# A change to a kernel

A Trainium2 kernel in raw Bass. Each change is traced through the code before it is run; then its result is given, and at the end why.

## The inputs

From the reference program:

~~~python
D_MODEL = 1024
BATCH = 1
SEQ = 2048
DEPTH = 2
DEC_BATCH = 1
DEC_SEQ = 32
PAST_LEN = 2048
CHUNK = 64
Q_BLOCK = 128
HEAD_DIM = 64
D_MIX = D_MODEL
A_WIDTH = D_MIX // 2
A_HEADS = A_WIDTH // HEAD_DIM
A_KV_HEADS = A_HEADS // 4
A_GROUP = A_HEADS // A_KV_HEADS
IDX_HEADS = A_HEADS
IDX_DIM = HEAD_DIM
IDX_W_SCALE = (IDX_HEADS * IDX_DIM) ** -0.5
TOPK_MAX = 256
B_WIDTH = D_MIX // 4
B_HEADS = B_WIDTH // HEAD_DIM
C_WIDTH = D_MIX // 4
C_HEADS = C_WIDTH // HEAD_DIM
ROPE_THETA = 10000.0
EPS = 1e-6
_SIZES = (A_WIDTH, A_KV_HEADS * HEAD_DIM, A_KV_HEADS * HEAD_DIM, A_WIDTH,
          IDX_HEADS * IDX_DIM, IDX_DIM, IDX_HEADS,
          B_WIDTH, B_WIDTH, B_WIDTH, B_WIDTH,
          C_WIDTH, C_WIDTH, C_WIDTH, C_WIDTH)
SPLIT_IDX = tuple(int(s) for s in np.cumsum(_SIZES)[:-1])
N_IN = int(sum(_SIZES))
kernel_name = 'hymba_dsa_hgrn2_retention_stream_step'
_drawn_inputs = setup_inputs
def setup_inputs(seed: int = 0) -> dict:
    key = jax.random.key(seed)
    ks = jax.random.split(key, 16)
    nrm = jax.random.normal
    f32 = jnp.float32
    return {
        'x_prompt': nrm(ks[0], (BATCH, SEQ, D_MODEL), f32),
        'x_sample': nrm(ks[1], (DEC_BATCH, DEC_SEQ, D_MODEL), f32),
        'cache_k': nrm(ks[2], (DEPTH, DEC_BATCH, PAST_LEN, A_KV_HEADS, HEAD_DIM), f32),
        'cache_v': nrm(ks[3], (DEPTH, DEC_BATCH, PAST_LEN, A_KV_HEADS, HEAD_DIM), f32),
        'cache_idx_k': nrm(ks[4], (DEPTH, DEC_BATCH, PAST_LEN, IDX_DIM), f32),
        'state_hgrn': 0.5 * nrm(ks[5], (DEPTH, DEC_BATCH, B_HEADS, HEAD_DIM, HEAD_DIM), f32),
        'state_ret': 4.0 * nrm(ks[6], (DEPTH, DEC_BATCH, C_HEADS, HEAD_DIM, HEAD_DIM), f32),
        'norm_g': 1.0 + 0.02 * nrm(ks[7], (DEPTH, D_MODEL), f32),
        'w_in': nrm(ks[8], (DEPTH, D_MODEL, N_IN), f32) * (D_MODEL ** -0.5),
        'q_norm_g': 1.0 + 0.02 * nrm(ks[9], (DEPTH, HEAD_DIM), f32),
        'k_norm_g': 1.0 + 0.02 * nrm(ks[10], (DEPTH, HEAD_DIM), f32),
        'hgrn_lb_logits': 0.5 * nrm(ks[11], (DEPTH, B_WIDTH), f32),
        'hgrn_norm_g': 1.0 + 0.02 * nrm(ks[12], (DEPTH, HEAD_DIM), f32),
        'ret_norm_g': 1.0 + 0.02 * nrm(ks[13], (DEPTH, HEAD_DIM), f32),
        'w_out': nrm(ks[14], (DEPTH, D_MIX, D_MODEL), f32) * (D_MIX ** -0.5),
    }
def setup_inputs(seed=0):
    import zlib
    import numpy as np
    out = dict(_drawn_inputs(seed))
    spreads = {}
    factors = {'q_norm_g': 27.395, 'hgrn_norm_g': 7.044, 'ret_norm_g': 6.365}
    for name, (base, spread) in spreads.items():
        noise = np.random.default_rng([zlib.crc32(name.encode()), seed]).standard_normal(out[name].shape)
        drawn = base * np.exp(spread * noise) if base else spread * noise
        out[name] = __import__('jax').numpy.asarray(drawn.astype(out[name].dtype))
    for name, factor in factors.items():
        out[name] = (out[name] * factor).astype(out[name].dtype)
    return out
~~~

## The kernel

This version passes the check below. Parts that the changes do not touch are left out, as marked.

~~~python
from contextlib import ExitStack
import numpy as np
import concourse.bass as bass
from concourse import mybir
F32 = mybir.dt.float32
BF16 = mybir.dt.bfloat16
F16 = mybir.dt.float16
I32 = mybir.dt.int32
ALU = mybir.AluOpType
ACT = mybir.ActivationFunctionType
AX_X = mybir.AxisListType.X
P = 128
# ... lines 13 to 28 left out
GROUPS = [("bqf", 512), ("big", 512), ("cqk", 512), ("cvg", 512), ("iq", 512), ("kvi", 328), ("aq", 512), ("ag", 512)]
GI = {n: i for i, (n, _) in enumerate(GROUPS)}
GOFF = {n: sum(w for _, w in GROUPS[:i]) for i, (n, _) in enumerate(GROUPS)}
N_IN = sum(w for _, w in GROUPS)
NG = len(GROUPS)
PJ_BANKS = 4
AX_BANKS = 3
CHAINS = 2
PIECE = 512
# ... lines 38 to 47 left out
def build(nc, xin, cache_k, cache_v, cache_i, st_h, st_r, norm_g, w_in, q_g, k_g, lb_logits, h_g, r_g, w_out,
          c_rope, c_ident, c_causal, c_dmat, c_lrow, c_ksc, c_gt, c_bmask, c_pow,
          xs, k_p, v_p, ik_p, hg_p, rt_p, k_s, v_s, ik_s, hg_s, rt_s):
    DEPTH, D = w_in.shape[0], w_out.shape[3]
    DC = D // P
    SEQ = k_p.shape[1]
    TS = k_s.shape[1]
    PAST = cache_k.shape[2]
    NB = SEQ // P
    NPB = PAST // P
    K_P, K_S = min(256, SEQ // 4), min(256, (PAST + TS) // 4)
    NBLK = NB + 1
    def scratch(name, shape, dt=F32):
        return nc.dram_tensor(name, shape, dt, kind="Internal").ap()
    k16_d = scratch("k16_d", [2, P, SEQ + TS], F16)
    ik16_d = scratch("ik16_d", [2, P, SEQ + TS], F16)
    q16_d, iq16_d = scratch("q16_d", [NBLK, P, 8 * P], F16), scratch("iq16_d", [NBLK, P, 8 * P], F16)
    w16_d = scratch("w16_d", [2, P, DC * N_IN], F16)
    ones_d = scratch("ones_d", [1, PAST + TS], F16)
    iw_d, y_d = scratch("iw_d", [NBLK, P, 8]), scratch("y_d", [NBLK, P, D])
    def rows(b):
        return (b * P, P) if b < NB else (SEQ, TS)
    def rows_in(l, r0, T):
        return xs[l, r0:r0 + T, :] if l else xin[r0:r0 + T, :]
    BLOCKS = [1, 0, 3, 5, 7, 4, 6, 10, 12, 9, 11, 13, 14, 15, NB, 8, 2]
    FIRST_SEARCHED = [b for b in BLOCKS if (b == NB and PAST + TS > K_S) or (b < NB and (b + 1) * P > K_P)][:2]
# ... lines 74 to 91 stand in the diff
        a, b = KEY_PARTS[part]
        for half in range(2):
            dst, cols = prompt_keys(n, half), slice(a, b)
            if n == 2:
                go(dst[:, a:b], ik16_d[half, :, cols], f"kp{n}{part}")
                continue
            for r in range(2 - half):
                go(dst[r * HD:(r + 1) * HD, a:b], k16_d[half, n * HD:(n + 1) * HD, cols], f"kp{n}{part}")
        if n < 2 and part == 0:
# ... lines 101 to 111 stand in the diff
    def group_halves(g):
        n0, wd = DC * GOFF[GROUPS[g][0]], DC * GROUPS[g][1]
        return n0, wd, arena[:, n0:n0 + wd], arena[:, DC * N_IN + n0:DC * N_IN + n0 + wd]
    def load_group(go, g):
        n0, wd, hi, lo = group_halves(g)
        for half, dst in enumerate((hi, lo)):
            go(dst, w16_d[half, :, n0:n0 + wd], f"w_stage_in{g}")
    def recurrent_half(l, sem, attention_sem, old):
        splits = l == 0
        prepares = l + 1 < DEPTH
        with ExitStack() as ctx:
# ... lines 123 to 163 left out
            S2, R2 = sb("S2", [P, 2, P]), sb("R2", [P, 2, P])
# ... lines 165 to 181 left out
            w_hi_ok, w_lo_ok = sem("w_hi_ok"), [sem(f"w_lo_ok{g}") for g in range(NG)]
# ... lines 183 to 187 left out
            proj, act_read, dve_read = sem("proj"), sem("act_read"), sem("dve_read")
# ... lines 189 to 193 left out
            oh_ok, or_ok, sqo_ok, msoh, rsoh, sh_ok, yb_ok = (sem(n) for n in (
# ... lines 195 to 201 left out
            st_q, st_iq, st_ki, st_k, st_v, st_y, st_st = (sem(n) for n in (
# ... lines 203 to 244 left out
            def head_square(state, j):
                r = slice(HD * (j % 2), HD * (j % 2) + HD)
                return state[r, j // 2, r]
            def wait(eng, s, value):
                if isinstance(value, int) and value <= 0:
                    return
                eng.wait_ge(s, value)
            block = ctx.enter_context(nc.Block())
            @block.sync
            def _(sp):
# ... lines 255 to 257 left out
                def store_pairs(dst, b, T, hi, lo, done):
                    for half, src in enumerate((hi, lo)):
                        for kv in range(2):
                            sp.dma_start(dst[b, half * HD:(half + 1) * HD, kv * 4 * T:(kv + 1) * 4 * T],
                                         src[kv * HD:(kv + 1) * HD, :, 0:T]).then_inc(done, 16)
# ... lines 263 to 272 left out
                def store_next(k):
# ... lines 274 to 276 left out
                    for half in range(2):
                        src = flat[:, 512 * (2 + half):512 * (3 + half)].bitcast(F16)[:, 0:wd]
                        sp.dma_start(w16_d[half, :, n0:n0 + wd], src).then_inc(next_st, 16)
                    if k + 1 < PAIRS:
# ... lines 281 to 288 stand in the diff
                else:
                    load_constants()
                    for g in range(AHEAD, NG):
# ... lines 292 to 299 left out
                for b in range(NBLK):
                    if b >= 1 and prepares:
                        store_next(2 * b - 2)
                    if b >= 1:
                        sp.wait_ge(ql_ok, b)
                        store_pairs(q16_d, b - 1, P, qh, ql, st_q)
# ... lines 306 to 308 left out
                    if b == NB:
                        sp.wait_ge(sh_ok, 2 * NB)
                        for j in range(4):
                            sp.dma_start(hg_p[l, j, :, :], head_square(S2, j)).then_inc(st_st, 16)
                            sp.dma_start(rt_p[l, j, :, :], head_square(R2, j)).then_inc(st_st, 16)
                        sp.wait_ge(st_st, 8 * 16)
                        for j in range(4):
                            sp.dma_start(head_square(S2, j), st_h[l, j, :, :]).then_inc(states_in, 16)
                            sp.dma_start(head_square(R2, j), st_r[l, j, :, :]).then_inc(states_in, 16)
# ... lines 318 to 323 left out
                    sp.dma_start(y_d[b, 0:T, 512:768], yb[0:T, :]).then_inc(st_y, 16)
                    sp.wait_ge(av_ok, b + 1)
                    sp.dma_start(dst_v[l, o0:o0 + T, :], av[0:T, :]).then_inc(st_v, 16)
# ... lines 327 to 360 stand in the diff
                    if b == 0 and prepares:
# ... lines 362 to 372 stand in the diff
                store_pairs(q16_d, NB, TS, qh, ql, st_q)
                sp.wait_ge(st_st, 16 * 16)
                sp.wait_ge(st_q, 64 * NBLK)
                sp.wait_ge(st_iq, 64 * NBLK)
                sp.wait_ge(st_ki, 64 * NBLK)
                sp.wait_ge(st_k, 32 * NBLK)
                sp.wait_ge(st_v, 32 * NBLK)
# ... lines 380 to 383 left out
            def _(pe):
                mm = nc.tensor.matmul
                def transposes(dst, src, T):
                    for c, s in enumerate(src):
                        last = nc.tensor.transpose(dst[:, c, 0:T], s, ident[0:T, 0:T])
                    return last
                def x_transposes(t):
                    for bank, src in enumerate((xh, xl)):
                        pe.wait_ge(xh_ok if bank == 0 else xl_ok, t + 1)
                        wait(pe, kiT_c if bank == 0 else iql_ok, t)
                        for k in range(DC):
                            last = nc.tensor.transpose(trh[bank][:, k, :], src[:, k * P:(k + 1) * P], identh[:])
                        last.then_inc(xT_ok, 1)
                def project(t, T, par, n, c0=0, c1=DC):
                    g = GI[n]
# ... lines 399 to 423 left out
                    if c1 == DC:
                        last.then_inc(proj, 1)
                def block_of(t, T, par):
# ... lines 427 to 443 left out
                    wait(pe, sh_ok, 2 * t)
# ... lines 445 to 474 left out
                    pe.wait_ge(sh_ok, 2 * t + 1)
# ... lines 476 to 510 left out
            def _(act):
# ... lines 512 to 519 left out
                def next_high(t, par, u):
# ... lines 521 to 523 left out
                    for i in range(2):
                        c, src, hi, _ = next_chunk(t, par, u, i)
                        A(hi, src, ACT.Copy, scale=ng_next[:, c:c + 1]).then_inc(next_hi, 1)
# ... lines 527 to 535 left out
                def read_proj(t, n):
                    act.wait_ge(proj, t * NG + GI[n] + 1)
                def block_of(t, T, par):
# ... lines 539 to 583 left out
                    A(gc[0:T, :], pj["cvg"][0:T, 256:512], ACT.Tanh, scale=UNSCALE / 2).then_inc(act_read, 1)
# ... lines 585 to 597 left out
                    kvi = pj["kvi"]
                    wait(act, st_v, 32 * t)
                    A(av[0:T, :], kvi[0:T, 128:256], ACT.Copy, scale=UNSCALE)
                    A(iw[0:T, :], kvi[0:T, 320:328], ACT.Copy, scale=IDX_W_SCALE * UNSCALE).then_inc(av_ok, 1)
                    wait(act, msk, t)
                    A(sqk[0:T, :], kvi[0:T, 0:128], ACT.Square, scale=UNSCALE).then_inc(sqk_ok, 1)
# ... lines 604 to 609 left out
                    wait(act, st_iq, 64 * t)
# ... lines 611 to 617 left out
                    wait(act, st_ki, 64 * t)
# ... lines 619 to 624 left out
                def query_high(t, T):
                    act.wait_ge(aqT_ok, t + 1)
                    wait(act, st_q, 64 * t)
# ... lines 628 to 636 left out
                    with act.Fori(1, NB - 1, 2) as t:
                        block_of(t, P, 1)
                        block_of(t + 1, P, 0)
# ... lines 640 to 645 stand in the diff
                    pool.wait_ge(src_ok, value)
                    nc.gpsimd.tensor_tensor(out, in_, mhalf[0:in_.shape[0], 0:in_.shape[1]], ALU.pow).then_inc(done, 1)
# ... lines 648 to 657 stand in the diff
                    pool.sem_clear(used)
                block_of(0, P)
                if NB > 1:
# ... lines 661 to 664 left out
            def _(dve):
# ... lines 666 to 671 left out
                def rotate(step, t, T, src, dst, nh, read=(), done=()):
                    cos, sin = rope[0:T, t, 0:HALF], rope[0:T, t, HALF:HD]
                    s3 = src.rearrange("p (g d) -> p g d", d=HALF)
                    s4 = src.rearrange("p (h g d) -> p h g d", g=2, d=HALF)
# ... lines 676 to 685 left out
                def state_update(step, state, decay, done, value):
# ... lines 687 to 693 left out
                def block_of(t, T, par):
                    base = t * DVE_STEPS if isinstance(t, int) else dve.snap(t * DVE_STEPS)
                    n = [0]
                    def step(ins, done=None, value=None):
                        if done is not None:
                            ins.then_inc(done, 1)
                            dve.wait_ge(done, value)
# ... lines 701 to 706 left out
                    kind = 0 if T == P else 1
                    nw = T // WIN
                    pj = {g: PJ[GI[g] % PJ_BANKS] for g in GI}
                    def read_proj(g):
                        dve.wait_ge(proj, t * NG + GI[g] + 1)
# ... lines 712 to 768 left out
                    dve.wait_ge(act_read, t * len(ACT_G) + ACT_G["cvg"])
# ... lines 770 to 802 left out
                    kvi = pj["kvi"]
# ... lines 804 to 840 left out
                def next_low(t, par, u):
                    dve.wait_ge(next_hi, 4 * t - 2 + 2 * u)
                    for i in range(2):
                        c, src, hi, lo = next_chunk(t, par, u, i)
# ... lines 845 to 896 left out
    def attention_half(l, sem, recurrent_sem, old):
        with ExitStack() as ctx:
# ... lines 899 to 902 left out
            wo = [in_arena(at, DC * D).rearrange("p (c n) -> p c n", c=DC) for at in (41280, HALF_BYTES + 41344)]
            keys = [[[prompt_keys(n, half) for half in range(2)] for n in range(3)],
                    [[sb(f"key{n}{h}_s", [P, LS], F16) for h in ("h", "l")] for n in range(2)]
                    + [[in_arena(HALF_BYTES + 2 * LS * half, LS) for half in range(2)]]]
            va = [prompt_values(), sb("va_s", [P, NPB + 1, 2, HD + 1])]
            identb = sb("identb", [P, 4, P], BF16)
# ... lines 909 to 918 stand in the diff
            pt = sb("pt", [P, 3, 512])
            oT = sb("oT", [P, 2, 512])
            yTh, yTl = sb("yTh", [P, DC, P], F16), sb("yTl", [P, DC, P], F16)
# ... lines 922 to 924 left out
            qx = in_arena(HALF_BYTES + 57728, 2 * 8 * P).rearrange("p (u n) -> p u n", u=2)
            small = [{n: in_arena(61824 + 4 * (8 * i + k), 1, F32)
                      for k, n in enumerate("rng mid cnta dlt lo hi chi need".split())} for i in range(3)]
            stp = in_arena(HALF_BYTES + 61824, 3 * (NIT + 1), F32).rearrange("p (u n) -> p u n", u=3)
# ... lines 929 to 932 left out
            names = ("stg_in0 stg_in1 hi_ok lo_ok pair_ok b_vp b_vs kp00 kp01 kp10 kp11 kp20 kp21 b_ks b_const b_prep b_iq0 b_iq1 b_q0 b_q1 b_q2 "
# ... lines 934 to 936 left out
            seq = BLOCKS
# ... lines 938 to 942 left out
            def searched(j):
                _, W, K = keys_of(j)
# ... lines 945 to 949 left out
            def nth(j):
                return sum(searched(i) for i in range(j))
# ... lines 952 to 955 left out
            searches = [j for j in range(NBLK) if searched(j)]
# ... lines 957 to 973 left out
            items = [("w", n, h) for n in range(DC) for h in range(D // PIECE)]
            S_ITEM = len(items)
            items += [("s", n, h) for n in (2, 0, 1) for h in range(PAST // PIECE)]
            LO_ROWS = (HD, HD, P)
            def pair_of(i):
                kind, n, h = items[i]
                cols = slice(h * PIECE, (h + 1) * PIECE)
                if kind == "w":
                    return stg[i % 2], wo[0][:, n, cols], wo[1][:, n, cols], W_SCALE
                r = LO_ROWS[n]
                return stg[i % 2], keys[1][n][0][:, cols], keys[1][n][1][0:r, cols], 1.0
            def staged(i):
# ... lines 986 to 1000 stand in the diff
                for u, (n, part) in enumerate(((2, 0), (0, 0), (1, 0), (2, 1), (0, 1), (1, 1))):
                    job("SP", "load_key", n, part, (1000 if n == 2 else 2000) if part == 0 else 4500, -4 + u / 10 if part == 0 else -1.6 + u / 10)
                for n in range(len(items)):
                    free = [] if n < 2 else [("pair", n - 2 - S_ITEM, 0) if n - 2 >= S_ITEM else ("low_half", n - 2, 0)]
                    job("SP", "load_item", n, 0, 1600, -0.7 + n / 40 if n < S_ITEM else 1.0 + n / 10, *free)
                    if n < S_ITEM:
                        job("ACT", "high_half", n, 0, 600, 0.2 + 0.025 * n, ("load_item", n, 0))
                        job("DVE", "low_half", n, 0, 750, 0.2 + 0.025 * n, ("high_half", n, 0))
                    else:
                        job("POOL", "pair", n - S_ITEM, 0, 2400, 1.0 + n / 10, ("load_item", n, 0))
                job("SP", "load_v", 0, 0, 6000, -1.5)
                job("SP", "load_v", 1, 0, 7000, 1.5)
# ... lines 1013 to 1015 left out
                for j in range(NBLK):
                    T, W = queries(j), keys_of(j)[1]
                    c = keys_of(j)[0]
                    def key(n, end):
                        return [("pair", PAST // PIECE * (2, 0, 1).index(n) + min((end - 1) // PIECE, PAST // PIECE - 1), 0), ("load_new_keys", 0, 0)] if c else [("load_key", n, int(end > KEY_PARTS[0][1]))]
                    u = nth(j)
                    job("SP", "load_q", j, 0, 100, j - 2, *([("logits", j - 3, n_main(j - 3) - 1)] if j >= 3 else []))
# ... lines 1023 to 1025 left out
                    if searched(j):
                        n = n_idx(j)
                        two = [("accumulate", searches[u - 2], n_idx(searches[u - 2]) - 1)] if u >= 2 else []
                        job("SP", "load_idx", j, 0, 200, j - 4, *two)
# ... lines 1030 to 1067 left out
                    for i, (k0, kw, kv) in enumerate(steps(j)):
# ... lines 1069 to 1071 left out
                        job("ACT", "exp", j, i, 3.33 * T + 60, wish + 1e-5, ("logits", j, i),
                            *([("values",) + main[-3]] if len(main) >= 3 else []))
                        before_first = [("out_copy", j - (kv == 0), 1 - kv)] if k0 == 0 and (j or kv) else []
                        job("PE", "values", j, i, 7.0 * T + 60, j + (i + 1) / n, ("exp", j, i), ("load_v", c, 0), *before_first)
                        main.append((j, i))
                    for kv in range(2):
                        job("ACT", "out_copy", j, kv, 3.33 * T + 60, j + 0.5 * (kv + 1), ("values", j, (kv + 1) * n // 2 - 1),
# ... lines 1079 to 1085 left out
                            *([("project", j - 1, 1)] if j else []))
                        job("DVE", "y_low", j, h, 4.16 * T + 160, j + 1.3 + 0.1 * h, ("y_high", j, h))
                    for h in range(2):
                        job("PE", "project", j, h, 5300, j + 1.46 + 0.16 * h, ("residual", j, 0) if h else ("y_low", j, 1),
# ... lines 1090 to 1096 stand in the diff
                    for e in heads:
                        pick = None
                        for kind, jobs in heads[e].items():
                            if at[e, kind] == len(jobs):
                                continue
                            name, cost, wish, needs = jobs[at[e, kind]]
                            if name in uses_bank and len(banks) >= AX_BANKS:
                                needs = needs + (uses_bank[banks[-AX_BANKS]],)
                            if all(x in seen for x in needs):
                                start = max([clock[e]] + [seen[x] for x in needs])
                                if pick is None or (start, wish) < pick[:2]:
                                    pick = (start, wish, kind, name, cost)
# ... lines 1109 to 1112 left out
                    e, (start, _, kind, name, cost) = best
                    at[e, kind] += 1
                    clock[e] = start + cost
                    seen[name] = clock[e] + lag[e]
                    order[e].append(name)
                    if name in uses_bank:
                        banks.append(name)
                assert all(at[e, kind] == len(heads[e][kind]) for e, kind in at), [heads[e][kind][at[e, kind]] for e, kind in at if at[e, kind] < len(heads[e][kind])]
                return order, banks
            order, ax_uses = plan()
            ax_of = {use: u for u, use in enumerate(ax_uses)}
            def ax_bank(kind, j, k):
# ... lines 1125 to 1127 left out
            def _(sp):
                def go(d, src, name):
                    sp.dma_start(d, src).then_inc(s[name], 16)
                def twice(dst, src, name):
                    go(dst[0:HD], src, name)
                    go(dst[HD:P], src, name)
                def load_idx(j, _):
                    u = nth(j)
                    if u >= 2:
                        sp.wait_ge(s["idx_ok"], before(searches[u - 1], n_idx))
                        sp.wait_ge(s["acc_ok"], before(searches[u - 1], n_idx))
                    load_index_queries(go, u, seq[j])
                def load_q(j, _):
                    if j >= 3:
                        sp.wait_ge(s["qkt_ok"], before(j - 2, n_main))
                    load_queries(go, j)
                def load_qx(j, _):
# ... lines 1145 to 1147 left out
                    go(qx[0:HD, j % 2, 0:8 * T], q16_d[seq[j], 0:HD, 0:8 * T], f"b_qx{j % 2}")
                def load_y(j, _):
# ... lines 1150 to 1152 left out
                    go(yt[0:T, j % 2, :], y_d[seq[j], 0:T, :], f"b_y{j % 2}")
                def load_x(j, _):
# ... lines 1155 to 1157 left out
                    go(xr[0:T, j % 2, :], rows_in(l, r0, T), f"b_x{j % 2}")
                def store(j, _):
                    r0, T = rows(seq[j])
# ... lines 1161 to 1167 stand in the diff
                    kind, n, h = items[i]
                    name, buf = f"stg_in{i % 2}", stg[i % 2]
                    if i >= 2:
                        sp.wait_ge(*paired(i - 2))
                    cols = slice(h * PIECE, (h + 1) * PIECE)
                    if kind == "w":
                        go(buf, w_out[l, :, n, cols], name)
                        return
                    twice(buf, cache_i[l, :, cols] if n == 2 else cache_k[l, n * HD:(n + 1) * HD, cols], name)
                def key_columns(dst, n, half, cols, name):
                    if n == 2:
                        go(dst, ik16_d[half, :, cols], name)
                    elif half == 0:
                        twice(dst, k16_d[half, n * HD:(n + 1) * HD, cols], name)
                    else:
                        go(dst[0:HD], k16_d[half, n * HD:(n + 1) * HD, cols], name)
                def load_new_keys(_, __):
                    for n in range(3):
                        for half in range(2):
                            key_columns(keys[1][n][half][:, PAST:LS], n, half, slice(SEQ, SEQ + TS), "b_ks")
# ... lines 1188 to 1194 stand in the diff
                    def go_ahead(d, src, name):
                        sp.dma_start(d, src).then_inc(recurrent_sem(name), 16)
                    j0 = seq.index(0)
                    sp.wait_ge(s["pair_ok"], len(items) - S_ITEM)
                    sp.wait_ge(s["lo_ok"], S_ITEM)
                    sp.wait_ge(s[f"b_st{j0 % 2}"], 16 * (j0 // 2 + 1))
                    go_ahead(x_tile[:], xs[l + 1, 0:P, :], "x_in")
                    go_ahead(ng_tile[:], norm_g[l + 1, :, :], "gains")
                    sp.wait_ge(s["idx_ok"], before(NBLK, n_idx))
                    sp.wait_ge(s["acc_ok"], before(NBLK, n_idx))
                    for p in range(CHAINS):
                        sp.wait_ge(s[f"cnt_ok{p}"], NIT * sum(chain(j) == p for j in searches))
                    sp.wait_ge(s["mneg_ok"], max(j for j in searches if nth(j) % 3 < 2) + 1)
# ... lines 1208 to 1213 stand in the diff
                sp.wait_ge(s["b_st0"], 16 * ((NBLK + 1) // 2))
                sp.wait_ge(s["b_st1"], 16 * (NBLK // 2))
            @block.tensor
            def _(pe):
                mm = nc.tensor.matmul
                key_pairs_seen = []
                def key_pair(c, n, end):
                    for part in range(1 + (end > KEY_PARTS[0][1])):
                        if (c, n, part) in key_pairs_seen:
# ... lines 1223 to 1229 stand in the diff
                def take_bank(kind, j, k):
                    u = ax_of[kind, j, k]
                    if u >= AX_BANKS:
# ... lines 1233 to 1239 left out
                    return AX[u % AX_BANKS]
                def logits_by_query(j, k):
                    c = keys_of(j)[0]
# ... lines 1243 to 1249 stand in the diff
                def indexer(j, k):
                    c = keys_of(j)[0]
# ... lines 1252 to 1258 stand in the diff
                    mm(ps[0:T, 0:wd], q, keys[c][2][0][:, c0:c0 + wd], start=True, stop=False)
                    mm(ps[0:T, 0:wd], q, keys[c][2][1][:, c0:c0 + wd], start=False, stop=True).then_inc(s["idx_ok"], 1)
                def max_row(j, kv):
# ... lines 1262 to 1287 left out
                def values(j, i):
                    c = keys_of(j)[0]
                    T = queries(j)
                    k0, kw, kv = steps(j)[i]
                    n = before(j, n_main) + i + 1
                    if j == 0 and i == 0:
                        pe.wait_ge(s["b_vp"], 32)
                    if seq[j] == NB and i == 0:
                        pe.wait_ge(s["b_vs"], 64)
                    if k0 == 0 and (j or kv):
                        pe.wait_ge(s["oT_ok"], 2 * j + kv)
                    pe.wait_ge(s["exp_ok"], n)
                    mm(PV[0:HD + 1, 0:4 * T], va[c][0:kw, k0 // P, kv, :], pt[0:kw, (n - 1) % 3, 0:4 * T],
                       start=(k0 == 0), stop=(k0 + kw == keys_of(j)[1])).then_inc(s["pv_ok"], 1)
# ... lines 1302 to 1342 left out
            def _(act):
                A = nc.scalar.activation
                def high_half(i, _):
                    act.wait_ge(*staged(i))
                    src, hi, _, scale = pair_of(i)
                    A(hi, src, ACT.Copy, scale=scale).then_inc(s["hi_ok"], 1)
                def relu(j, k):
# ... lines 1350 to 1355 left out
                    A(rl[0:T, (n - 1) % 3, 0:wd], ax_bank("idx", j, k)[0:T, 0:wd], ACT.Relu).then_inc(s["relu_ok"], 1)
# ... lines 1357 to 1394 left out
            def _(pool):
# ... lines 1396 to 1403 left out
                for used in old:
                    pool.sem_clear(used)
                def pair(n, _):
                    i = S_ITEM + n
                    pool.wait_ge(*staged(i))
                    src, hi, lo, _ = pair_of(i)
                    G.tensor_copy(hi, src).then_inc(s["pair_hi"], 1)
                    pool.wait_ge(s["pair_hi"], n + 1)
                    r = LO_ROWS[items[i][1]]
                    G.tensor_tensor(lo, src[0:r], hi[0:r], ALU.subtract).then_inc(s["pair_ok"], 1)
# ... lines 1414 to 1422 left out
                def bisect(j, i):
                    _, W, K = keys_of(j)
# ... lines 1425 to 1438 left out
            def _(dve):
                V = nc.vector
                step = Steps(dve, s["b_step"])
                def low_half(i, _):
                    dve.wait_ge(s["hi_ok"], i + 1)
                    src, hi, lo, scale = pair_of(i)
# ... lines 1445 to 1494 left out
                                           op1=ALU.add).then_inc(s["res_ok"], 1)
                def accumulate(j, k):
                    T = queries(j)
# ... lines 1498 to 1504 stand in the diff
                    if h == 0:
                        V.tensor_scalar(o, src, w1, None, ALU.mult).then_inc(s["acc_ok"], 1)
                    else:
                        dve.wait_ge(s["acc_ok"], n - back)
                        V.scalar_tensor_tensor(out=o, in0=src, scalar=w1, in1=o, op0=ALU.mult,
                                               op1=ALU.add).then_inc(s["acc_ok"], 1)
                def bracket(j, _):
                    W, T = keys_of(j)[1], queries(j)
                    v = {n: t[0:T, :] for n, t in small[nth(j) % 3].items()}
                    dve.wait_ge(s["acc_ok"], before(j + 1, n_idx))
                    if nth(j) == 0:
                        dve.wait_ge(s["b_const"], 16)
                    step(V.tensor_reduce(v["rng"], sc[nth(j) % 3][0:T, 0:W], AX_X, ALU.max, apply_absolute_value=True))
                    step(V.tensor_scalar(v["rng"], v["rng"], 1e-30, 2.0, ALU.max, ALU.mult))
                    step(V.tensor_scalar(v["rng"].bitcast(I32), v["rng"].bitcast(I32), 0x7F800000, None, ALU.bitwise_and))
                    step(V.tensor_scalar(stp[0:T, nth(j) % 3, :], pw[0:T, :], v["rng"], None, ALU.mult))
                    if seq[j] < NB:
                        step(V.memset(sc[nth(j) % 3][0:CHUNK, W - CHUNK:W], -BIG))
                    V.memset(v["mid"], 0.0).then_inc(s["mid0_ok"], 1)
                def mask(j, part):
                    _, W, K = keys_of(j)
                    T = queries(j)
                    out = mneg[j % 3][0:T, 0:W]
                    if part == 0 and j >= 3:
                        dve.wait_ge(s["qkt_ok"], before(j - 2, n_main))
                    if not searched(j):
                        if part == 3:
# ... lines 1532 to 1556 left out
    with ExitStack() as whole:
# ... lines 1558 to 1604 left out
        sems = {"recurrent": {}, "attention": {}}
        def half_sem(half):
            def one(name):
                if name not in sems[half]:
                    sems[half][name] = sem(name)
                return sems[half][name]
            return one
        of_recurrent, of_attention = half_sem("recurrent"), half_sem("attention")
        for l in range(DEPTH):
            recurrent_half(l, of_recurrent, of_attention, list(sems["attention"].values()))
            attention_half(l, of_attention, of_recurrent, list(sems["recurrent"].values()))
        left = list(sems["attention"].values())
        with nc.Block() as block:
            @block.gpsimd
            def _(pool):
                for used in left[0::3]:
                    pool.sem_clear(used)
            @block.vector
            def _(dve):
                for used in left[1::3]:
                    dve.sem_clear(used)
            @block.scalar
            def _(act):
                for used in left[2::3]:
                    act.sem_clear(used)
def shape_constants(seq, past, ts):
    nb = seq // P
    half = HD // 2
# ... lines 1633 to 1651 left out
    for v, T in enumerate((P, ts)):
# ... lines 1653 to 1661 left out
    at, cols = 0, {}
# ... lines 1663 to 1708 left out
~~~

## The check

Each version is built for the chip and then run in the instruction-level simulator with its race detector on. The run must end, and the outputs must be finite and agree with the reference within bounds. A version can fail by a data race, a semaphore race, a deadlock, NaN or inf, wrong values, a read of memory that it has not written, or a refusal by the build. The simulator fills memory that was never written with NaN and refuses most reads of bytes that still belong to an earlier tile. The race detector takes semaphore waits and drains, with what follows from them, as order. Queue order serves between TensorE's matmuls and transposes, except in the row-tile case below; on another engine it does not order a compute instruction's write after an earlier compute instruction's read, whatever the distance. It also counts as data races, when nothing orders them, two engines on one PSUM bank and 32-partition quadrant, reads included; two matmuls from different row tiles of one tiling mode into one bank and quadrant; and two Pool instructions in which different Q7 cores both read or both write the same 16 partitions, the cores being counted from each operand's start partition. A wait on an engine's compute instruction covers its earlier compute instructions. Most reads of SBUF or PSUM bytes last written under another tensor's name are refused, padding included.

## Change 1, to the kernel above

~~~diff
--- before.py
+++ after.py
@@ -74,18 +74,18 @@
     KEY_PARTS = ((0, 512), (512, SEQ))
     LS = PAST + TS
     HALF_BYTES = 2 * DC * N_IN
-    AHEAD = 3
+    AHEAD = 2
     def in_arena(at, n, dt=F16):
         part = arena[:, at // 2:at // 2 + n * (1 if dt in (F16, BF16) else 2)]
         return part if dt == F16 else part.bitcast(dt)
     def prompt_keys(n, half):
-        return in_arena((HALF_BYTES + 24960, HALF_BYTES + 33152, 0)[n] + 2 * SEQ * half, SEQ)
+        return in_arena((HALF_BYTES + 16640, HALF_BYTES + 24832, 0)[n] + 2 * SEQ * half, SEQ)
     def index_queries():
         return in_arena(16512, 2 * 8 * P).rearrange("p (u n) -> p u n", u=2)
     def index_weights():
         return in_arena(20608, 2 * 8, F32).rearrange("p (u n) -> p u n", u=2)
     def score_queries():
-        return in_arena(26816, 3 * 8 * P).rearrange("p (u n) -> p u n", u=3)
+        return in_arena(20672, 3 * 8 * P).rearrange("p (u n) -> p u n", u=3)
     def prompt_values():
         return in_arena(32960, NB * 2 * (HD + 1), F32).rearrange("p (b k d) -> p b k d", b=NB, k=2)
     def load_prompt_keys(go, n, part):
@@ -101,11 +101,17 @@
             go(prompt_keys(n, 1)[HD:HD + 1, :], ones_d[:, 0:SEQ], f"kp{n}{part}")
     def load_queries(go, j):
         T = rows(BLOCKS[j])[1]
-        go(score_queries()[:, j % 3, 0:8 * T], q16_d[BLOCKS[j], :, 0:8 * T], f"b_q{j % 3}")
+        go(score_queries()[:, j % 3, 0:8 * T], q16_d[BLOCKS[j], :, 0:8 * T], f"b_q{j % 3}" if j else "kp00")
     def load_index_queries(go, u, b):
         T = rows(b)[1]
-        go(index_queries()[:, u % 2, 0:8 * T], iq16_d[b, :, 0:8 * T], f"b_iq{u % 2}")
-        go(index_weights()[0:T, u % 2, :], iw_d[b, 0:T, :], f"b_iq{u % 2}")
+        go(index_queries()[:, u % 2, 0:8 * T], iq16_d[b, :, 0:8 * T], f"b_iq{u % 2}" if u else "kp20")
+        go(index_weights()[0:T, u % 2, :], iw_d[b, 0:T, :], f"b_iq{u % 2}" if u else "kp20")
+    def queries_loaded(j):
+        return (f"b_q{j % 3}", 16 * (j // 3 + (j % 3 > 0))) if j else ("kp00", 80)
+    def index_queries_loaded(u):
+        return (f"b_iq{u % 2}", 32 * (u // 2 + u % 2)) if u else ("kp20", 64)
+    def keys_loaded(n, part):
+        return f"kp{n}{part}", ((80, 48), (64, 48), (64, 32))[n][part]
     def load_prompt_values(go, l):
         for h in range(2):
             go(prompt_values()[:, :, h, 0:HD], v_p[l, :, h * HD:(h + 1) * HD].rearrange("(b p) d -> p b d", p=P), "b_vp")
@@ -281,8 +287,6 @@
                         load_next(k + 1)
                 def go_own(d, src, name):
                     sp.dma_start(d, src).then_inc(sem(name), 16)
-                def go_ahead(d, src, name):
-                    sp.dma_start(d, src).then_inc(attention_sem(name), 16)
                 if splits:
                     load_x(0)
                     sp.dma_start(ng[:], norm_g[l, :, :]).then_inc(gains, 16)
@@ -327,34 +331,10 @@
                     sp.dma_start(iw_d[b, 0:T, :], iw[0:T, :]).then_inc(st_v, 16)
                     sp.wait_ge(iql_ok, b + 1)
                     store_pairs(iq16_d, b, T, iqh, iql, st_iq)
-                    if b == NB:
-                        sp.wait_ge(proj, NG * NB + GI["cqk"] + 1)
-                        sp.wait_ge(st_ki, 64 * NB)
-                        load_prompt_keys(go_ahead, 2, 0)
-                        load_prompt_keys(go_ahead, 2, 1)
-                        sp.wait_ge(st_iq, 64 * NB)
-                        sp.wait_ge(st_v, 32 * NB)
-                        load_index_queries(go_ahead, 0, FIRST_SEARCHED[0])
-                        sp.wait_ge(proj, NG * NB + GI["iq"] + 1)
-                        sp.wait_ge(st_q, 64 * NB)
-                        load_queries(go_ahead, 0)
                     sp.wait_ge(ki_ok, b + 1)
                     sp.dma_start(dst_k[l, o0:o0 + T, :], ak[0:T, :]).then_inc(st_k, 16)
                     sp.dma_start(dst_i[l, o0:o0 + T, :], ik2[0:T, 0:HD]).then_inc(st_k, 16)
                     sp.wait_ge(kiT_c, b + 1)
-                    if b == NB:
-                        sp.wait_ge(proj, NG * NB + GI["kvi"] + 1)
-                        load_prompt_keys(go_ahead, 0, 0)
-                        load_prompt_keys(go_ahead, 1, 0)
-                        load_index_queries(go_ahead, 1, FIRST_SEARCHED[1])
-                        load_prompt_keys(go_ahead, 0, 1)
-                        load_prompt_keys(go_ahead, 1, 1)
-                        load_queries(go_ahead, 1)
-                        load_queries(go_ahead, 2)
-                        load_prompt_values(go_ahead, l)
-                        sp.wait_ge(sh_ok, 2 * NB + 1)
-                        for j in range(4):
-                            sp.dma_start(hg_s[l, j, :, :], head_square(S2, j)).then_inc(st_st, 16)
                     for half in range(2):
                         sp.dma_start(k16_d[half, :, r0:r0 + T], kiT[:, 2 * half, 0:T]).then_inc(st_ki, 16)
                         sp.dma_start(ik16_d[half, :, r0:r0 + T], kiT[:, 2 * half + 1, 0:T]).then_inc(st_ki, 16)
@@ -362,11 +342,12 @@
                         if splits:
                             sp.wait_ge(*low_done(len(chunks) - 1))
                         load_next(0)
+                    if b == NB:
+                        sp.wait_ge(sh_ok, 2 * NB + 1)
+                        for j in range(4):
+                            sp.dma_start(hg_s[l, j, :, :], head_square(S2, j)).then_inc(st_st, 16)
                     sp.wait_ge(yb_ok, 2 * b + 2)
                     sp.dma_start(y_d[b, 0:T, 768:1024], yc[0:T, :]).then_inc(st_y, 16)
-                    if b == NB:
-                        for j in range(4):
-                            sp.dma_start(rt_s[l, j, :, :], head_square(R2, j)).then_inc(st_st, 16)
                     sp.wait_ge(dve_read, len(DVE_G) * (b + 1))
                     sp.dma_start(y_d[b, 0:T, 0:512], ga[0:T, :]).then_inc(st_y, 16)
                 sp.wait_ge(ql_ok, NBLK)
@@ -640,6 +621,9 @@
                 block_of(NB - 1, P, 1)
                 block_of(NB, TS, 0)
                 query_high(NB, TS)
+                act.wait_ge(sh_ok, 2 * NB + 2)
+                for j in range(4):
+                    nc.scalar.dma_start(rt_s[l, j, :, :], head_square(R2, j)).then_inc(st_st, 16)
             @block.gpsimd
             def _(pool):
                 def rsqrt(src_ok, done, out, in_, value):
@@ -648,10 +632,27 @@
                 def block_of(t, T):
                     if T == P:
                         rsqrt(x_ms, x_rs, rsx[:], ssx[:], t + 2)
+                    else:
+                        attention_loads()
                     rsqrt(msoh, rsoh, rso[0:T, 0, :], sso[0:T, 0, :], 2 * t + 1)
                     rsqrt(msk, rsk_ok, rsk[0:T, :], ssk[0:T, :], t + 1)
                     rsqrt(msa, rsa_ok, rsa[0:T, :], ssa[0:T, :], t + 1)
                     rsqrt(msoh, rsoh, rso[0:T, 1, :], sso[0:T, 1, :], 2 * t + 2)
+                def attention_loads():
+                    def go(d, src, name):
+                        nc.gpsimd.dma_start(d, src).then_inc(attention_sem(name), 16)
+                    pool.wait_ge(proj, NG * NB + GI["cvg"] + 1)
+                    pool.wait_ge(st_ki, 64 * NB)
+                    pool.wait_ge(st_iq, 64 * NB)
+                    pool.wait_ge(st_v, 32 * NB)
+                    pool.wait_ge(st_q, 64 * (NB - 1))
+                    load_prompt_keys(go, 2, 0)
+                    load_index_queries(go, 0, FIRST_SEARCHED[0])
+                    load_queries(go, 0)
+                    load_prompt_keys(go, 0, 0)
+                    load_prompt_keys(go, 2, 1)
+                    pool.wait_ge(proj, NG * NB + GI["iq"] + 1)
+                    load_prompt_keys(go, 1, 0)
                 pool.wait_ge(prep, 1)
                 rsqrt(x_ms, x_rs, rsx[:], ssx[:], 1)
                 for used in old:
@@ -909,10 +910,10 @@
             sel = sb("sel", [P, HD + 1], BF16)
             WMAX = max(SEQ, LS)
             sc = [in_arena(8192, WMAX, F32), in_arena(HALF_BYTES + 8320, WMAX, F32), sb("sc2", [P, WMAX])]
-            rl = in_arena(20672, 3 * 512, F32).rearrange("p (u n) -> p u n", u=3)
+            rl = in_arena(26816, 3 * 512, F32).rearrange("p (u n) -> p u n", u=3)
             mneg = [sb("mneg0", [P, WMAX], BF16), sb("mneg1", [P, WMAX], BF16), in_arena(57664, WMAX, BF16)]
             ghi = sb("ghi", [P, WMAX], BF16)
-            signs = [in_arena(HALF_BYTES + 16640 + 2 * WMAX * i, WMAX, BF16) for i in range(CHAINS)]
+            signs = [in_arena(HALF_BYTES + 33024 + 2 * WMAX * i, WMAX, BF16) for i in range(CHAINS)]
             junk = sb("junkb", [P, 2, 512], BF16)
             iq16, q16, iw = index_queries(), score_queries(), index_weights()
             yt, xr = sb("yt", [P, 2, D]), sb("xr", [P, 2, D])
@@ -986,15 +987,11 @@
                 return s[f"stg_in{i % 2}"], 16 * sum(1 + (items[j][0] == "s") for j in range(i % 2, i + 1, 2))
             def paired(i):
                 return (s["lo_ok"], i + 1) if i < S_ITEM else (s["pair_ok"], i - S_ITEM + 1)
-            LOADED = ([("load_key", n, part) for n in range(3) for part in range(2)] + [("load_q", j, 0) for j in range(3)]
-                      + [("load_idx", j, 0) for j in searches[:2]] + [("load_v", 0, 0)])
+            LOADED = [("load_key", 0, 0), ("load_key", 1, 0), ("load_key", 2, 0), ("load_key", 2, 1), ("load_q", 0, 0),
+                      ("load_idx", searches[0], 0)]
             def plan():
                 heads = {e: {} for e in ("SP", "PE", "ACT", "POOL", "DVE")}
-                seen = {}
                 def job(eng, kind, j, k, cost, wish, *needs, line=""):
-                    if (kind, j, k) in LOADED:
-                        seen[kind, j, k] = 0.0
-                        return
                     heads[eng].setdefault(f"{kind}{line}", []).append(((kind, j, k), cost, wish, needs))
                 def spread(t0, t1, i, n):
                     return t0 + (t1 - t0) * (i + 0.5) / n
@@ -1090,7 +1087,7 @@
                             ("low_half", S_ITEM - 1, 0))
                         job("DVE", "residual", j, h, 720, j + 1.54 + 0.16 * h, ("project", j, h), ("load_x", j, 0))
                 lag = {"SP": 5000, "PE": 250, "ACT": 180, "POOL": 200, "DVE": 120}
-                clock, order, banks = dict.fromkeys(heads, 0.0), {e: [] for e in heads}, []
+                seen, clock, order, banks = {}, dict.fromkeys(heads, 0.0), {e: [] for e in heads}, []
                 at = {(e, kind): 0 for e in heads for kind in heads[e]}
                 while True:
                     best = None
@@ -1161,7 +1158,9 @@
                     sp.wait_ge(s["res_ok"], 2 * j + 2)
                     go(xs[l + 1, r0:r0 + T, :], xr[0:T, j % 2, :], f"b_st{j % 2}")
                 def load_v(c, _):
-                    for h in range(2):
+                    if c == 0:
+                        load_prompt_values(go, l)
+                    for h in range(2 * c):
                         go(va[1][:, 0:NPB, h, 0:HD], cache_v[l, :, :, h * HD:(h + 1) * HD], "b_vs")
                         go(va[1][0:TS, NPB, h, 0:HD], v_s[l, :, h * HD:(h + 1) * HD], "b_vs")
                 def load_item(i, _):
@@ -1188,7 +1187,7 @@
                     for n in range(2):
                         go(keys[1][n][1][HD:HD + 1, :], ones_d[:, :], "b_ks")
                 does = {"load_idx": load_idx, "load_q": load_q, "load_qx": load_qx, "load_y": load_y, "load_x": load_x, "store": store,
-                        "load_v": load_v, "load_item": load_item,
+                        "load_v": load_v, "load_item": load_item, "load_key": lambda n, part: load_prompt_keys(go, n, part),
                         "load_new_keys": load_new_keys}
                 go(pw[:], c_pow[:, :], "b_const")
                 def next_layer():
@@ -1208,6 +1207,8 @@
                     for g in range(AHEAD):
                         load_group(go_ahead, g)
                 for kind, j, k in order["SP"]:
+                    if (kind, j, k) in LOADED:
+                        continue
                     if (kind, j) == ("store", NBLK - 1) and l + 1 < DEPTH:
                         next_layer()
                     does[kind](j, k)
@@ -1223,7 +1224,8 @@
                             continue
                         key_pairs_seen.append((c, n, part))
                         if c == 0:
-                            pe.wait_ge(s[f"kp{n}{part}"], 32 if n == 2 else 64 - 16 * part)
+                            name, value = keys_loaded(n, part)
+                            pe.wait_ge(s[name], value)
                         else:
                             pe.wait_ge(*paired(items.index(("s", n, PAST // PIECE - 1))))
                             pe.wait_ge(s["b_ks"], 160)
@@ -1243,7 +1245,8 @@
                     T = queries(j)
                     h, _, c0, wd = max_tiles(j)[k]
                     if k == 0:
-                        pe.wait_ge(s[f"b_q{j % 3}"], 16 * (j // 3 + 1))
+                        name, value = queries_loaded(j)
+                        pe.wait_ge(s[name], value)
                     key_pair(c, h // GRP, c0 + wd)
                     mm(take_bank("qk", j, k)[0:T, 0:wd], q16[:, j % 3, h * T:(h + 1) * T], keys[c][h // GRP][0][:, c0:c0 + wd],
                        start=True, stop=True).then_inc(s["qk_ok"], 1)
@@ -1252,7 +1255,8 @@
                     T = queries(j)
                     h, c0, wd, _ = idx_tiles(j)[k]
                     if k == 0:
-                        pe.wait_ge(s[f"b_iq{nth(j) % 2}"], 32 * (nth(j) // 2 + 1))
+                        name, value = index_queries_loaded(nth(j))
+                        pe.wait_ge(s[name], value)
                     key_pair(c, 2, c0 + wd)
                     ps = take_bank("idx", j, k)
                     q = iq16[:, nth(j) % 2, h * T:(h + 1) * T]
@@ -1498,7 +1502,8 @@
                     h, c0, wd, back = idx_tiles(j)[k]
                     n = before(j, n_idx) + k + 1
                     if k == 0:
-                        dve.wait_ge(s[f"b_iq{nth(j) % 2}"], 32 * (nth(j) // 2 + 1))
+                        name, value = index_queries_loaded(nth(j))
+                        dve.wait_ge(s[name], value)
                     dve.wait_ge(s["relu_ok"], n)
                     src, w1 = rl[0:T, (n - 1) % 3, 0:wd], iw[0:T, nth(j) % 2, h:h + 1]
                     o = sc[nth(j) % 3][0:T, c0:c0 + wd]
~~~

### Trace

1. The diff, hunk by hunk.
 - Layout: `AHEAD` 3 to 2; prompt keys 0 and 1 move to HALF+16640 and HALF+24832; score queries move to 20672.
 - Semaphores: query set 0 signals `kp00`, index set 0 signals `kp20`; new count helpers.
 - Recurrent SP: all `go_ahead` loads removed; `hg_s` stores moved; `rt_s` stores removed.
 - ACT: issues four `rt_s` stores on `st_st` after `sh_ok` 2*NB+2.
 - Pool: `attention_loads` in the last block.
 - Attention: `rl` to 26816, `signs` to HALF+33024; `LOADED` shrinks and its jobs now stay in the plan; SP skips them, and `load_v`/`load_key` really load.
 - PE and DVE waits use the helpers.

2. Arena map. DC=8 and N_IN=3912, so HALF_BYTES=62592 and each column takes 16 bytes. Per half: bqf 0-8192, big to 16384, cqk to 24576, cvg to 32768, iq to 40960, kvi to 46208, aq to 54400, ag to 62592.
 High half in attention: keys 2 at 0-8192, sc0 8192-16512, index queries to 20608, weights to 20672, score queries 6144 bytes to 26816, `rl` 6144 to 32960, values 8320 to 41280, `wo` to 57664. No overlap.
 Low half: sample keys 2 at 0-8320, sc1 to 16640, keys 0 to 24832, keys 1 to 33024, `signs` 2*4160 to 41344, `wo` from 41344 to 57728, `qx` after. No overlap, and the offsets abut exactly.

3. Do the Pool loads overwrite weights still being read? After `pool.wait_ge(proj, NG * NB + GI["cvg"] + 1)` groups up to byte 32768 of either half are done for the last block. Keys 2 (0-8192), index data (16512-20672), query slot 0 (20672-22720) and keys 0 (HALF+16640 to 24832) all lie below. Keys 1 end at HALF+33024, 256 bytes into iq; the load stands after the wait for `GI["iq"] + 1`. The ones row of keys 1 spans all of SEQ and is inside that same load. A wait on a TensorE instruction covers its earlier ones, so the reads are ordered.

4. Are the DRAM sources complete? `k16_d`/`ik16_d`: four DMAs a block, 64 each, wait 64*NB. `iq16_d`: 64*NB. `iw_d`: 32 a block on `st_v`, wait 32*NB. `q16_d`: wait 64*(NB-1)=960, blocks 0 to 14; the block read is `BLOCKS[0]`=1.
 Could block 15's stores help reach 960 early? They follow `ql_ok` of block 15, whose `query_high` begins with `wait(act, st_q, 64 * t)`, t=15, that is 960. So no later increment can stand in. `av`/`iw`, the index queries and the keys have the same guard (`wait(act, st_v, 32 * t)`, `wait(act, st_iq, 64 * t)`, `wait(act, st_ki, 64 * t)`), so those counts are exact too. The writer of `ones_d` is left out; the earlier SP load read it before this change, and Pool is ordered behind SP's DMAs through block 15, so only an SP wait placed later than that would matter.

5. Completion counts. `kp00`: two half-0 copies, one half-1, one ones row, plus queries, 5*16=80. `kp01`: 48. `kp10`: 64; `kp11`: 48. `kp20`: two keys plus two index DMAs, 64; `kp21`: 32. The table matches. All waits on `kp00` and `kp20` use the full total, so mixing several DMAs on one semaphore is harmless; the Trainium skill warns that only the full count means the data landed.
 Slots: j=1 `b_q1` 16, j=3 `b_q0` 16*(1+0)=16 (first on it), j=4 `b_q1` 32, last j=16: `b_q1` 16*(5+1)=96 for loads 1,4,7,10,13,16. Index u=1: `b_iq1` 32; u=2: `b_iq0` 32; u=3: `b_iq1` 64. All right.

6. Is everything loaded once? Pool does keys (2,0), (0,0), (2,1), (1,0), index set 0, query set 0; `LOADED` names those six. SP does (0,1), (1,1), queries from 1, index from the second search, values. `load_v(0)`: two DMAs on `b_vp`, wait 32, with `range(0)` empty; `load_v(1)`: four on `b_vs`, wait 64. The first search is block 3, as block 1 gives 256 > 256 false; it equals `FIRST_SEARCHED[0]`.

7. Does the plan still order? `seen` starts empty and `load_key` etc. become jobs, so consumers wait on them in the model. Skipping done jobs on SP only removes work, so a valid order remains valid. The skipped ones are issued in the earlier block, and PE still waits on their semaphores.

8. Clears. Pool clears `old` (attention semaphores) at the start of the recurrent half, before `block_of(0, P)`; `attention_loads` comes later on the same engine. The increments therefore follow the clear in program order, more directly than when SP issued them.

9. `st_st`. Eight prompt stores, then `sp.wait_ge(st_st, 8 * 16)`, then four `hg_s` and four `rt_s`: 16*16 at the end, as waited. Could ACT's increments satisfy the 128 early? ACT waits for `sh_ok` 2*NB+2, the R2 update of the sample block, and that block's state is loaded by DMAs issued after the 128 wait; the lines where PE awaits `states_in` are left out but unchanged. S2 for `hg_s` still has `sh_ok` 2*NB+1. The DMAs from ACT are HWDGE, no cast; the Pool ones are SWDGE, no cast, F16 to F16 and F32 to F32. Legal.

10. `next_layer` prefetch: two groups, bytes 0-16384 of either half: keys 2, sc0, sample keys 2, sc1. It waits `pair_ok`, `idx_ok`, `acc_ok`, `cnt_ok`, `mneg_ok`. `signs`, `rl`, queries now lie above it, which only shrinks what must be free. The next half loads `range(AHEAD, NG)`, so group 2 is not lost.

11. Does Pool block a cycle? Pool holds back `rsqrt(msoh, rsoh, ..., 2t+1)` for block NB until iq is projected. The store waits concern block 15 and earlier, whose rsqrts are already issued; block NB's `x_rs` was issued in block 15 with t+2. The iq group takes bank 4%4=0, freed when bqf is read, and the recurrent output whose mean square feeds `msoh` itself needs bqf, so that read comes first. A cycle would need PE to reach iq only after something that waits behind one of the rsqrts Pool holds back, such as `sh_ok` 2t+1 if DVE awaited `rsoh` before that update. The PE and DVE orders there are left out; nothing printed shows such a cycle.

12. Weighing. Layout, counts, clears and plan all close. The riskiest new access is the Pool load of keys 1 over the iq weights, closed by `pool.wait_ge(proj, NG * NB + GI["iq"] + 1)`. The remaining doubt is the in-order Pool wait of step 11, a possible deadlock, with an unseen `ones_d` order behind it. The forecast is a pass.

Verdict before the run: it passes the check (chance of passing: 79 in 100).

### Result

The version failed with a semaphore race.

~~~text
SemaphoreRace: Pool (I-21827) drains, which waits for semaphore $197 kp20 to reach 128, the software DGE's count for the DMAs it queued on it, but the semaphore is at 64 after being decremented or cleared without a dma_reset: on hardware Pool is still waiting (dma_reset the semaphore before clearing it).
~~~

## Trying a fix

Pool's drain expects `kp20` at 128, the software DGE's running count, but finds 64. `attention_loads` puts four DMAs on it per layer: two halves of key 2, index queries and weights, 4*16=64. With `DEPTH` 2 that makes 128. Between the layers `pool.sem_clear(used)` zeroes the semaphore but not that count. The line that sets this off is `nc.gpsimd.dma_start(d, src)`; SP's loads kept no such count. `kp00`, `kp10` and `kp21` share the slip, and the closing clears of `left` would meet it too. Either a reset must precede every clear, three engines' clears at the end included, or the loads must leave the software DGE. Issuing them from ACT mends all four semaphores at once and still relieves SP.

~~~diff
--- before.py
+++ after.py
@@ -515,4 +515,18 @@
                     act.wait_ge(xT_ok, 2 * t + 1)
                     A(hTh[:, par], trh[0], ACT.Copy).then_inc(hTh_ok, 1)
+                def attention_loads():
+                    def go(d, src, name):
+                        nc.scalar.dma_start(d, src).then_inc(attention_sem(name), 16)
+                    act.wait_ge(proj, NG * NB + GI["kvi"] + 1)
+                    act.wait_ge(st_ki, 64 * NB)
+                    act.wait_ge(st_iq, 64 * NB)
+                    act.wait_ge(st_v, 32 * NB)
+                    act.wait_ge(st_q, 64 * (NB - 1))
+                    load_prompt_keys(go, 2, 0)
+                    load_index_queries(go, 0, FIRST_SEARCHED[0])
+                    load_queries(go, 0)
+                    load_prompt_keys(go, 0, 0)
+                    load_prompt_keys(go, 2, 1)
+                    load_prompt_keys(go, 1, 0)
                 def read_proj(t, n):
                     act.wait_ge(proj, t * NG + GI[n] + 1)
@@ -579,4 +593,6 @@
                     kvi = pj["kvi"]
                     wait(act, st_v, 32 * t)
+                    if T != P:
+                        attention_loads()
                     A(av[0:T, :], kvi[0:T, 128:256], ACT.Copy, scale=UNSCALE)
                     A(iw[0:T, :], kvi[0:T, 320:328], ACT.Copy, scale=IDX_W_SCALE * UNSCALE).then_inc(av_ok, 1)
@@ -633,25 +649,8 @@
                     if T == P:
                         rsqrt(x_ms, x_rs, rsx[:], ssx[:], t + 2)
-                    else:
-                        attention_loads()
                     rsqrt(msoh, rsoh, rso[0:T, 0, :], sso[0:T, 0, :], 2 * t + 1)
                     rsqrt(msk, rsk_ok, rsk[0:T, :], ssk[0:T, :], t + 1)
                     rsqrt(msa, rsa_ok, rsa[0:T, :], ssa[0:T, :], t + 1)
                     rsqrt(msoh, rsoh, rso[0:T, 1, :], sso[0:T, 1, :], 2 * t + 2)
-                def attention_loads():
-                    def go(d, src, name):
-                        nc.gpsimd.dma_start(d, src).then_inc(attention_sem(name), 16)
-                    pool.wait_ge(proj, NG * NB + GI["cvg"] + 1)
-                    pool.wait_ge(st_ki, 64 * NB)
-                    pool.wait_ge(st_iq, 64 * NB)
-                    pool.wait_ge(st_v, 32 * NB)
-                    pool.wait_ge(st_q, 64 * (NB - 1))
-                    load_prompt_keys(go, 2, 0)
-                    load_index_queries(go, 0, FIRST_SEARCHED[0])
-                    load_queries(go, 0)
-                    load_prompt_keys(go, 0, 0)
-                    load_prompt_keys(go, 2, 1)
-                    pool.wait_ge(proj, NG * NB + GI["iq"] + 1)
-                    load_prompt_keys(go, 1, 0)
                 pool.wait_ge(prep, 1)
                 rsqrt(x_ms, x_rs, rsx[:], ssx[:], 1)
~~~

The six loads no longer enter the software DGE, so no count survives a clear. Consumer totals stay 80 and 64 where they were. ACT waits for the same stores, and for `kvi`, which it is about to read; that covers the `cvg` and `iq` reads. Those stores belong to block NB-1 or earlier, so a deadlock is unlikely. The remaining risk is an order that Pool's draining supplied, or another fault hidden in the second layer. Chance of passing: 80 in 100.

The patched version passed the check.

The run confirms that with these loads off the software DGE the check passes; the patched version was not run on a chip. It cures the fault. ACT now issues them after `kvi`, where Pool issued them after `cvg` and, for keys 1, after `iq`; its in-order stream holds `av` behind the store waits. The try's "Either" is too narrow: semaphores left uncleared, with waits that count on, would also keep the two counts equal.

## Why change 1 failed

The rule, which comes from the message: the software DGE keeps a running count per semaphore, a Pool drain waits for that count, and `sem_clear` leaves it standing unless a `dma_reset` goes before. Before the change the same semaphores were cleared, but SP issued their loads, so Pool held no count on them. By the message, a chip's Pool would still be waiting in that drain.

The trace in hindsight. Step 8 went wrong. It says the "increments therefore follow the clear in program order, more directly than when SP issued them". That order holds, but the step tested the clear only for order against the increments, and assumed that a cleared semaphore is as good as new for whichever engine increments it. Step 9 noted that "the Pool ones are SWDGE" but checked only casts, not what the software generator remembers. Step 12 carried the error on when it counted the clears among what "all close".

The printed code showed the reuse: `sems[half]` hands out one semaphore per name through `for l in range(DEPTH)`, and a clear stands between the two uses. Following one Pool-loaded name into the second layer was the missing step.

The totals of step 5 for the Pool-loaded names are right for one layer. Step 11's doubt did not materialise in the failing run: Pool reached a drain with two layers' loads counted. That drain stands in no printed line, and `attention_loads` holds none, so Pool had got past the waits there in both layers. The pass cannot settle it for Pool, since the patched version puts the waits on ACT. For step 4's `ones_d` it shows an order only behind ACT's waits, which name the same store counts.

To carry over. When DMAs are issued from the Pool queue, follow each of their semaphores through every clear, decrement and reuse. If one is cleared or decremented without a `dma_reset` before it, the software DGE's count stays cumulative and a later Pool drain can wait for a value that the semaphore does not reach.
